# One transformer block with adaptive norms, two attention branches and feed-forward

A Trainium2 kernel in raw Bass, and a series of changes to it. Each change is traced through the code, then its result is given.

The kernel runs one transformer block with hand-written semaphores. The scalar, pool, vector and tensor engines walk the same list `SCHED`, which `schedule()` builds from projection chunks, index scores, top-k rounds and 40 attention units. Weights and activations are split into a high and a low part, and the tensor engine sums three products of these parts in the two PSUM buffers of `pj`. `tile_of` numbers the `pj` tiles in list order and `takers` names the engine that empties each one. `pj_full` counts finished tiles, `pj_act` and `pj_dve` count emptied ones, and `qk_ready` protects the key and query buffers that later heads overwrite.

## The inputs

The reference program's inputs, by name, type and shape:

~~~text
x_prompt: float32 [1, 512, 1024]
x_sample: float32 [1, 64, 1024]
cache_a_k: float32 [1, 1, 256, 2, 64]
cache_a_v: float32 [1, 1, 256, 2, 64]
cache_idx_k: float32 [1, 1, 256, 64]
cache_b_k: float32 [1, 1, 256, 4, 2, 64]
cache_b_v: float32 [1, 1, 256, 4, 128]
c_prompt: float32 [1, 1024]
c_sample: float32 [1, 1024]
w_ada: float32 [1, 1024, 6144]
b_ada: float32 [1, 6144]
g_pre_mix: float32 [1, 1024]
g_post_mix: float32 [1, 1024]
g_pre_ffn: float32 [1, 1024]
g_post_ffn: float32 [1, 1024]
w_in: float32 [1, 1024, 4936]
lam_q1: float32 [1, 64]
lam_k1: float32 [1, 64]
lam_q2: float32 [1, 64]
lam_k2: float32 [1, 64]
w_o_a: float32 [1, 512, 1024]
w_o_b: float32 [1, 512, 1024]
w_out: float32 [1, 1024, 1024]
w_gate: float32 [1, 1024, 2816]
w_up: float32 [1, 1024, 2816]
w_down: float32 [1, 2816, 1024]
~~~

## The kernel

This version passes the check below. Parts that the changes do not touch are left out, as marked.

~~~python
import math
from contextlib import ExitStack
import numpy as np
import concourse.bass as bass
from concourse import mybir
F32 = mybir.dt.float32
F32R = mybir.dt.float32r
ALU = mybir.AluOpType
ACT = mybir.ActivationFunctionType
AX = mybir.AxisListType
P = 128
D = 1024
KC = D // P
NS, NP_ = 64, 512
T = NS + NP_
HALF = T // 2
PAST = 256
KEYS = PAST + T
HD = 64
FF = 2816
FC = FF // P
AW, AKV, IQ, IH = 512, 128, 512, 8
BW = 512
TOPK_P, TOPK_S = min(256, NP_ // 4), min(256, (PAST + NS) // 4)
VW = AKV + BW
VWI = VW + IH
VH = VWI // 2
EPS = 1e-6
SCALE = HD ** -0.5
IDX_SCALE = (IH * HD) ** -0.5
LAM_INIT = 0.8 - 0.6 * math.exp(-0.3 * 0)
OUT_OF_REACH = -2e38
TAKEN = -3e38
FAR = 1e30
BLK_DOWN = FC // 2
QCOL = [0] + [NS + P * i for i in range(4)]
KCOL = [0] + [PAST + NS] * 4
NKEY = [PAST + NS, P, 2 * P, 3 * P, 4 * P]
NMOV = [max(n, 256) for n in NKEY]
NBLK = [-(-n // P) for n in NKEY]
VBLK = [0, 3, 3, 3, 3]
QUSE = [NS, P, P, P, P]
ROUNDS = [TOPK_S // 8, 0] + [TOPK_P // 8] * 3
MBOFF = [sum(NKEY[:i]) for i in range(5)]
NG = 8
NU = NG * 5
RING, RAW, RAW0 = 3, 3, 7
C_STAT0 = 5
RING_A, RAW_A = 3, 2
RAW_V = 7
N_ADA, N_ADA0 = 48, 16
GATES = [(name, d) for d in range(KC) for name in ("ga", "gb")]
FILL_B = [("qb", 1), *GATES[0:2], ("kb", 2), ("qb", 2), *GATES[2:4], ("kb", 3), ("qb", 3), *GATES[4:7],
          ("ka", 0), ("qa", 0), *GATES[7:9]]
FILL_A = [("qa", 1), GATES[9], ("qa", 2), GATES[10], ("qa", 3), *GATES[11:16]]
OT_ORDER = (4, 5, 6, 7, 0, 1, 2, 3)
RES_POOL = (2, 5)
RES_DVE = (0, 1, 3, 4, 6, 7)
RES_ORDER = (0, 1, 3, 2, 4, 6, 5, 7)
def plan():
    ch = [("ada", n, q) for n in range(4) for q in range(4)]
    ch += [("ki", 0)] + [("qi", j) for j in range(4)]
    ch += [("kb", 0), ("qb", 0), ("kb", 1)]
    ch += FILL_B + FILL_A
    ch += [("wo", d) for d in range(KC)]
    return ch
CH = plan()
C_OUT = len(CH)
C_GU = C_OUT + KC
C_DN = C_GU + 2 * FC
AT = {c: i for i, c in enumerate(CH)}
ROPES = [c for c in CH if c[0] in ("ki", "qi", "kb", "qb", "ka", "qa")]
ROPE_AT = {c: i for i, c in enumerate(ROPES)}
KTILES = [c for c in ROPES if c[0][0] == "k"]
KT_AT = {c: i for i, c in enumerate(KTILES)}
N_KI = ROPE_AT[("qi", 3)] + 1
def slot(c):
    return (c - C_DN + 1) % RING
def raw_slot(c):
    return (c - N_ADA0) % RAW
def schedule():
    s = []
    def project(c, waiting, values=()):
        s.extend([("part", AT[c], 0, KC)] + [("split", w) for w in waiting] + [("end", AT[c])]
                 + [("vsplit", k) for k in values])
        return [AT[c]]
    last = []
    for c, values in zip(ROPES[:N_KI], ((), (0, 1, 2), (3, 4, 5), (6, 7), ())):
        last = project(c, last, values)
    s += [("split", c) for c in last] + [("vload",)]
    rounds = [(t, r) for t in (4, 3, 2, 0) for r in range(ROUNDS[t])]
    def topk(k):
        nonlocal s, rounds
        s += [("topk",) + r for r in rounds[:k]]
        rounds = rounds[k:]
    for t in (4, 3, 2, 0, 1):
        s += [("v", t)]
        if t != 1:
            s += [("idx", t, h) for h in range(IH)] + [("idxmask", t)]
        topk(5)
    last = project(("kb", 0), [])
    last = project(("qb", 0), last)
    topk(3)
    last = project(("kb", 1), last)
    fill = {u: [] for u in range(NU + 3)}
    def spread(chunks, u, periods):
        stream = [(AT[c], k) for c in chunks for k in range(KC)]
        for i, (c, k) in enumerate(stream):
            fill[u + i * periods // len(stream)] += [("part", c, k, k + 1)] + ([("end", c)] if k == KC - 1 else [])
    spread(FILL_B, 0, 20)
    spread(FILL_A[:2], 20, 4)
    spread(FILL_A[2:], 24, NU + 3 - 24)
    split_in = {u: [] for u in range(NU + 3)}
    split_in[2] = last
    def split_period(c, u):
        name, j = CH[c]
        return min(u + 3, 5 * (4 * (name[1] == "a") + j) - 1)
    for u in range(NU + 3):
        for x in fill[u]:
            if x[0] == "end" and CH[x[1]] in ROPE_AT:
                split_in[split_period(x[1], u)].append(x[1])
    share = [0] * (NU + 3)
    load = [sum(2.0 if CH[c] in KT_AT else 0.8 for c in split_in[u]) for u in range(20)]
    for _ in rounds:
        u = min(range(20), key=lambda u: load[u])
        share[u] += 1
        load[u] += 1.0
    turns = []
    for u in range(NU + 3):
        cut = (len(fill[u]) + 1) // 2
        if u < NU:
            s += [("qk", u)]
        if 0 < u <= NU:
            s += [("comb", u - 1)]
        if 1 < u < NU + 2:
            s += [("tr", u - 2, 0)]
        if u < NU:
            s += [("exp", u)]
        s += [("split", c) for c in split_in[u]]
        if u == 23:
            s += [("bscale",)]
            cut = len(fill[u])
            turns += [("otr", h, 4 + h) for h in range(4)]
        if u in (28, 33, 38):
            turns += [("otr", (u - 28) // 5, (u - 28) // 5)]
        for part, half in ((fill[u][:cut], 0), (fill[u][cut:], 1)):
            for x in part:
                s.append(x)
                if x[0] == "end":
                    s += turns
                    turns = []
            if half == 0:
                if u >= 3:
                    s += [("pv", u - 3)]
            elif 21 < u < NU + 2:
                s += [("tr", u - 2, 1)]
        if u == 22:
            s += [("bnorm",)]
        topk(share[u])
    assert not rounds and not turns
    return s
def sets_before(u):
    return u if u <= 20 else 20 + 2 * (u - 20)
def build(nc, a, o):
    with ExitStack() as ctx:
        base = -(-nc.sbuf_base // 64) * 64
        at = {"x": base}
        def sb(name, shape, dt=F32, where=None):
            n = int(np.prod(shape[1:])) * 4
            off = where
            if where is None:
                off = at["x"]
                at["x"] += -(-n // 32) * 32
            assert off + n <= nc.sbuf_usable_end, name
            return nc.alloc_sbuf_tensor_at(name, shape, dt, offset=off), off + n
        cos, _ = sb("cos", [P, T])
        sin, _ = sb("sin", [P, T])
        off_cos, off_sin = base, base + T * 4
        off_cs = at["x"]
        cstat, _ = sb("cstat", [P, KC * 4 + P - 4], F32R)
        cs4 = cstat[:, 0:KC * 4].rearrange("p (k f) -> p k f", f=4)
        row, _ = sb("row", [P, 512])
        ident, _ = sb("ident", [P, P])
        ones, _ = sb("ones", [P, P])
        ada, _ = sb("ada", [P, 48, 2])
        bada, _ = sb("bada", [P, 48, 2])
        gains, _ = sb("gains", [P, 4, KC])
        gs, _ = sb("gs", [P, 2, KC, 2])
        gg, _ = sb("gg", [P, 2, KC, 2])
        ct, _ = sb("ct", [P, KC, 2])
        cf, _ = sb("cf", [P, KC, 2])
        hmask, _ = sb("hmask", [P, 2])
        wis, _ = sb("wis", [P, 5, IH])
        lam, _ = sb("lam", [P, 3])
        eps, _ = sb("eps", [P, 1])
        nmx, _ = sb("nmx", [P, NU, 2])
        esum, _ = sb("esum", [P, NU, 2])
        rsum, _ = sb("rsum", [P, NU, 2])
        nlr, _ = sb("nlr", [P, 20])
        osq, _ = sb("osq", [P, 20])
        orms, _ = sb("orms", [P, 20])
        top8, _ = sb("top8", [P, 8])
        scratch, _ = sb("scratch", [P, 1])
        t4, _ = sb("t4", [P, 4, 4])
        raw_off = at["x"]
        raw, _ = sb("raw", [P, RAW, 1024])
        rawd, _ = sb("rawd", [P, 2, BLK_DOWN * P], where=raw_off)
        off_whi = at["x"]
        whi, _ = sb("whi", [P, RING, 1024], F32R)
        off_wlo = at["x"]
        wlo, _ = sb("wlo", [P, RING, 1024], F32R)
        off_d = ((RING * 1024 - BLK_DOWN * P) * 4, (RING * 1024 - 2 * BLK_DOWN * P) * 4)
        assert slot(C_DN - 1) == 0 and off_d[0] >= 4096 and off_d[1] >= 0
        dhi = [sb(f"dhi{k}", [P, BLK_DOWN * P], F32R, off_whi + off_d[k])[0] for k in range(2)]
        dlo = [sb(f"dlo{k}", [P, BLK_DOWN * P], F32R, off_wlo + off_d[k])[0] for k in range(2)]
        h_off = at["x"]
        hh, e1 = sb("hh", [P, KC, T], F32R)
        hl, _ = sb("hl", [P, KC, T], F32R)
        ymix, _ = sb("ymix", [P, KC, T], where=h_off)
        xres, _ = sb("xres", [P, KC, T], where=h_off + KC * T * 4)
        A0 = at["x"]
        A1 = A0 + KC * T * 4 * 1 + 2 * FC * T * 4
        assert A1 <= nc.sbuf_usable_end, (A1, nc.sbuf_usable_end)
        qi_h, n = sb("qi_h", [P, 4, T], F32R, A0)
        qi_l, n = sb("qi_l", [P, 4, T], F32R, n)
        oT, _ = sb("oT", [P, KC, T], F32, A0)
        ki, e = sb("ki", [P, 2, 2, KEYS], F32R, n)
        ob, _ = sb("ob", [P, 20, P], F32, n)
        kz0, n = sb("kz0", [P, 2, 2, KEYS], F32R, e)
        kz1, n = sb("kz1", [P, 2, 2, KEYS], F32R, n)
        off_q0 = n
        q0, n = sb("q0", [P, 2, T], F32R, n)
        q1, n = sb("q1", [P, 2, T], F32R, n)
        pt, pe_ = sb("pt", [P, 3, 512], F32, n)
        wv_h, n = sb("wv_h", [P, KC, VWI], F32R, e)
        wv_l, n = sb("wv_l", [P, KC, VWI], F32R, n)
        n = max(n, pe_)
        v_off = n
        vt, n = sb("vt", [P, 7, VWI], F32, n)
        mb, n = sb("mb", [P, MBOFF[4] + NKEY[4]], F32, n)
        e_off = n
        ee, n = sb("ee", [P, 3, 2, 512], F32, n)
        assert v_off + 7 * VWI * 4 + RAW_V * VWI * 4 <= n
        rawv, _ = sb("rawv", [P, RAW_V, VWI], F32, v_off + 7 * VWI * 4)
        z, n = sb("z", [P, T], F32, n)
        zc, n = sb("zc", [P, T], F32, n)
        zs, n = sb("zs", [P, T], F32, n)
        ro, n = sb("ro", [P, 2, KEYS], F32, n)
        on, n = sb("on", [P, P], F32, n)
        gz = [sb("gz0", [P, T], F32, n)[0], sb("gz1", [P, T], F32, A0 + 3 * T * 4)[0]]
        assert n + T * 4 <= nc.sbuf_usable_end, (n, nc.sbuf_usable_end)
        raw0, n = sb("raw0", [P, RAW0, 1024], F32, A0)
        assert n <= e
        sq0, n = sb("sq0", [P, KC, T], F32, e)
        assert n <= v_off
        xt, n = sb("xt", [P, KC, T], F32, v_off)
        lamv, n = sb("lamv", [P, 4, HD], F32, n)
        acc0, n = sb("acc0", [P, T], F32, n)
        hf0, n = sb("hf0", [P, 3, T], F32, n)
        rstd0, n = sb("rstd0", [P, T], F32, n)
        rms0, n = sb("rms0", [P, T], F32, n)
        assert n <= nc.sbuf_usable_end
        mh, n = sb("mh", [P, KC, T], F32R, A0)
        ml, n = sb("ml", [P, KC, T], F32R, n)
        off_oth = n
        oth, n = sb("oth", [P, KC, T], F32R, n)
        assert n <= off_q0
        gate0, n = sb("gate0", [P, 2, T], F32, off_q0)
        otl, n = sb("otl", [P, KC, T], F32R, n)
        mt, n = sb("mt", [P, T], F32, n)
        gate1, n = sb("gate1", [P, 2, T], F32, n)
        gates = (gate0, gate1)
        rawa, n = sb("rawa", [P, RAW_A, 1024], F32, n)
        ahi, n = sb("ahi", [P, RING_A, 1024], F32R, n)
        alo, n = sb("alo", [P, RING_A, 1024], F32R, n)
        x1, _ = sb("x1", [P, KC, T], F32, A0)
        sq1, n = sb("sq1", [P, KC, T], F32, off_oth)
        xr1, n = sb("xr1", [P, KC, T], F32, n)
        hf1, n = sb("hf1", [P, KC, T], F32, n)
        rstd1, n = sb("rstd1", [P, T], F32, n)
        rms1, n = sb("rms1", [P, T], F32, n)
        rstd2, n = sb("rstd2", [P, T], F32, n)
        acc1, _ = sb("acc1", [P, T], F32, off_cos)
        acc2, _ = sb("acc2", [P, T], F32, off_cs)
        fh, n = sb("fh", [P, FC, T], F32R, A0 + KC * T * 4)
        fl, n = sb("fl", [P, FC, T], F32R, n)
        assert n <= A1
        ft, _ = sb("ft", [P, T], F32, off_cos)
        sg, _ = sb("sg", [P, T], F32, off_sin)
        rms3, _ = sb("rms3", [P, T], F32, off_cos)
        sq2, _ = sb("sq2", [P, KC, T], F32, h_off + KC * T * 4)
        rstd3, _ = sb("rstd3", [P, T], F32, off_sin)
        hh2 = nc.alloc_sbuf_tensor_at("hh2", [P, KC, T], F32R, offset=h_off)
        hl2 = nc.alloc_sbuf_tensor_at("hl2", [P, KC, T], F32R, offset=h_off + KC * T * 4)
        g_raw = nc.dram_tensor("g_raw", (KC, P, 2, T), F32, kind="Internal").ap()
        def pb(name, shape):
            return ctx.enter_context(nc.psum_tensor(name, shape, F32))
# ... lines 298 to 301 left out
        def sem(name):
            return ctx.enter_context(nc.semaphore(name))
# ... lines 304 to 310 left out
        down_in = [sem(f"down_in{i}") for i in range(2)]
        cache_in = [sem(f"cache_in{i}") for i in range(len(KTILES))]
        k_out = [sem(f"k_out{i}") for i in range(len(KTILES))]
        vp_out, vs_out = sem("vp_out"), sem("vs_out")
        y_out = sem("y_out")
# ... lines 316 to 352 left out
        SCHED = schedule()
        takers = []
        tile_of = {}
        def tile(who, *names):
            for name in names:
                tile_of[name] = len(takers)
            takers.append(who)
        tile("A", "stat0")
        for s in SCHED:
            if s[0] == "end":
                tile("A", s[1])
            elif s[0] == "v":
                tile("A", ("v", s[1]))
            elif s[0] == "otr":
                tile("D", ("otr", s[2]))
        tile("D", ("otr", 3))
        for d in range(KC):
            tile("D", ("ob", d))
            tile("D", ("oa", d))
        T_OUT = len(takers)
        takers += ["A"] * KC
        tile_of["stat1"] = len(takers); takers.append("A")
        tile_of["stat2"] = len(takers); takers.append("A")
        T_GU = len(takers)
        takers += ["A", "D"] * FC
        T_DN = len(takers)
        takers += ["A"] * KC
        tile_of["stat3"] = len(takers); takers.append("A")
        def full(n):
            return n + 1
        def taken(n, who):
            return takers[:n + 1].count(who)
        def pj_free(pe, n):
            if n >= 2:
                who = takers[n - 2]
                pe.wait_ge(pj_act if who == "A" else pj_dve, taken(n - 2, who))
        SPANS = ((1, 0, NS), (0, NS, T))
        HALF_SPANS = (((1, 0, NS), (0, NS, HALF)), ((0, HALF, T),))
        def two(ap):
            return ap.rearrange("p (a b) -> p a b", a=2)
        def pj_view(n):
            return pj[n % 2][:, :, 0:HALF]
        def lo_count(c):
            return c + 1 - N_ADA0
        def wait_lo(eng, c):
            if c < N_ADA0:
                eng.wait_ge(w_lo_dve, c + 1)
            else:
                eng.wait_ge(w_lo, lo_count(c))
        def wait_raw(eng, c):
            if c < N_ADA0:
                eng.wait_ge(raw0_in[c % RAW0], 16 * (c // RAW0 + 1))
            else:
                eng.wait_ge(raw_in[raw_slot(c)], 16 * ((c - N_ADA0) // RAW + 1))
        def raw_of(c):
            return raw0[:, c % RAW0, :] if c < N_ADA0 else raw[:, raw_slot(c), :]
        def wait_used(eng, c, turns=None, chunks=0):
            if c >= C_DN:
                d, k = divmod(c - C_DN, 2)
# ... lines 412 to 424 left out
            else:
                tile = tile_of[c]
            eng.wait_ge(pj_full, full(tile) if turns is None else turns * chunks + full(tile))
        def slot_free(eng, c):
            if c >= RING:
                wait_used(eng, c - RING)
        def wait_x1(eng, n, kc):
            if kc in RES_POOL:
                eng.wait_ge(x1_pool, n * len(RES_POOL) + RES_POOL.index(kc) + 1)
            else:
                eng.wait_ge(x1_dve, n * len(RES_DVE) + RES_DVE.index(kc) + 1)
        def half_turn(eng):
            eng.tensor_tensor(zs[:, :], zs[:, :], sin[:, :], ALU.mult).then_inc(zs_ready, 1)
        def kz_of(c):
            name, j = c
            return ki if name == "ki" else (kz1 if name == "kb" and j % 2 else kz0)
        def q_of(c):
            name, j = c
            if name == "qi":
                return qi_h[:, j, :], qi_l[:, j, :]
            t = q1 if j % 2 else q0
            return t[:, 0, :], t[:, 1, :]
        def q_scale(c):
            return 1.0 if c[0] == "qi" else -SCALE
        def rope_dst_free(eng, c):
            name, j = c
            if name == "kb":
                if j < 2:
                    eng.wait_ge(pj_full, full(tile_of[("v", 1)]))
                else:
                    eng.wait_ge(qk_ready, 5 * (j - 1))
            elif name == "qb":
                if j >= 2:
                    eng.wait_ge(qk_ready, 5 * (j - 1))
            elif name == "ka":
                eng.wait_ge(qk_ready, 15)
            elif name == "qa":
                eng.wait_ge(qk_ready, 5 * (3 + j))
        def unit(u):
            g, i = divmod(u, 5)
            return g, 4 - i, g < 4
        def last_rope(g):
            return ROPE_AT[("qb", g)] if g < 4 else ROPE_AT[("qa", g - 4)]
        block = ctx.enter_context(nc.Block())
        @block.sync
        def _(sp):
# ... lines 471 to 484 left out
            def load_v(k):
                if k >= RAW_V:
                    sp.wait_ge(wv_lo, k - RAW_V + 1)
                sp.dma_start(rawv[:, k % RAW_V, :], a["w_v"][k]).then_inc(rawv_in[k % RAW_V], 16)
            def load_ada(k):
                if k >= RAW_A:
                    sp.wait_ge(a_lo, k - RAW_A + 1)
                if k < N_ADA - N_ADA0:
                    sp.dma_start(rawa[:, k % RAW_A, :], a["w_ada"][N_ADA0 + k]).then_inc(rawa_in[k % RAW_A], 16)
            def load_gates(d):
                if d >= 2:
                    sp.wait_ge(m_ready, d - 1)
                sp.dma_start(gates[d % 2][:, :, :], g_raw[d]).then_inc(g_in[d % 2], 16)
# ... lines 498 to 516 left out
            for c in range(N_ADA0 + 3, C_OUT + 10):
# ... lines 518 to 528 left out
                if i == 0:
                    sp.wait_ge(pt_used, sets_before(NU))
                    for out_sem in (vp_out, vs_out, *k_out):
                        sp.wait_ge(out_sem, 16)
# ... lines 533 to 538 left out
                if i >= 0:
# ... lines 540 to 542 left out
                    if 1 <= i < KC - 1:
                        load_gates(i + 1)
                if c - 2 > AT[KTILES[0]] and c - 2 < C_OUT and CH[c - 2] in KT_AT:
                    load_keys(CH[c - 2])
            wait_used(sp, AT[("gb", KC - 1)])
# ... lines 548 to 574 left out
        def _(act):
            def hi(c):
                wait_raw(act, c)
                slot_free(act, c)
                act.activation(whi[:, slot(c), :], raw_of(c), ACT.Copy).then_inc(w_hi, 1)
            def hi_v(k):
                act.wait_ge(rawv_in[k % RAW_V], 16 * (k // RAW_V + 1))
                act.activation(wv_h[:, k, :], rawv[:, k % RAW_V, :], ACT.Copy).then_inc(wv_hi, 1)
# ... lines 583 to 592 left out
            def rows(n):
                act.wait_ge(ada_used, 4 * (n + 1))
                if n:
                    act.wait_ge(ada_cols, n)
                act.activation(row[0:4, :], lg[0:4, n % 2, :], ACT.Copy).then_inc(ada_sb, 1)
            def rms(tile, dst, n):
                act.wait_ge(pj_full, full(tile))
                act.wait_ge(consts, 3)
                act.activation(two(dst[:, :]), pj_view(tile), ACT.Sqrt, bias=eps[:, 0:1], scale=1.0 / D)\
                   .then_inc(pj_act, 1)
# ... lines 603 to 641 left out
            def gate_evac(name, d):
                n, i = tile_of[AT[(name, d)]], GATES.index((name, d))
                act.wait_ge(pj_full, full(n))
                if i >= 2:
# ... lines 646 to 649 left out
            def gate(d):
                act.wait_ge(g_in[d % 2], 16 * (d // 2 + 1))
                act.activation(gates[d % 2][:, :, :], gates[d % 2][:, :, :], ACT.Sigmoid).then_inc(gate_ready, 1)
            def squares(u):
                act.wait_ge(o_ready, u + 1)
                if u:
                    act.wait_ge(osq_ready, u)
                act.activation(on[:, :], ob[:, u, :], ACT.Square, accum_out=osq[:, u:u + 1]).then_inc(osq_ready, 1)
            ix = 0
            sets = 0
            for s in SCHED:
                if s[0] == "end":
                    c = s[1]
                    if CH[c] in ROPE_AT:
# ... lines 664 to 688 left out
                elif s[0] == "exp":
                    u = s[1]
                    g, t, diff = unit(u)
                    if u == 0:
                        act.wait_ge(ix_acc, 32)
                    if not diff:
                        act.wait_ge(lg_read, u + 1)
                    act.wait_ge(mx_ready, u + 1)
                    for m in range(2):
                        src = lg[:, m, 0:NKEY[t]] if diff else ee[:, u % 3, m, 0:NKEY[t]]
                        ins = act.activation(ee[:, u % 3, m, 0:NKEY[t]], src, ACT.Exp, bias=nmx[:, u, m:m + 1],
                                             scale=-1.0, accum_out=esum[:, u, m:m + 1])
                        if diff and m == 0:
                            ins.then_inc(lg_read, 1)
                    ins.then_inc(e_ready, 1)
                elif s[0] == "tr" and not (s[2] and s[1] < 20):
                    g, t, diff = unit(s[1])
                    act.wait_ge(tr_ready, sets + 1)
# ... lines 707 to 710 left out
                    sets += 1
                elif s[0] == "pv" and 0 < s[1] < 20:
                    squares(s[1] - 1)
                elif s[0] == "bnorm":
# ... lines 715 to 729 left out
            for kc in OT_ORDER:
                if kc == 3:
                    act.wait_ge(pj_dve, taken(tile_of[("otr", 3)], "D"))
                act.activation(oth[:, kc, :], oT[:, kc, :], ACT.Copy).then_inc(ot_hi, 1)
                if kc in (5, 6, 7):
# ... lines 735 to 750 left out
            def y_tile(n, d, sq):
                act.wait_ge(pj_full, full(n))
                act.activation(two(sq[:, d, :]), pj_view(n), ACT.Square).then_inc(ysq_ready, 1)
                act.activation(two(ymix[:, d, :]), pj_view(n), ACT.Copy).then_inc(pj_act, 1)
            def gained(n, d, h):
                for w, c0, c1 in HALF_SPANS[h]:
                    ins = act.activation(ymix[:, d, c0:c1], pj[n % 2][:, h, c0 - h * HALF:c1 - h * HALF], ACT.Copy,
                                         scale=gg[:, 1, d, w:w + 1])
                return ins
            def f_tile(n, d):
                act.wait_ge(pj_full, full(n))
                act.activation(two(sq2[:, d, :]), pj_view(n), ACT.Square).then_inc(ysq_ready, 1)
                gained(n, d, 0)
                gained(n, d, 1).then_inc(pj_act, 1)
# ... lines 765 to 788 left out
            def hi_down(d, k):
                act.wait_ge(down_in[k], 16 * (d + 1))
                wait_used(act, C_DN + 2 * d + k - 2)
                act.activation(dhi[k][:, :], rawd[:, k, :], ACT.Copy).then_inc(w_hi, 1)
# ... lines 793 to 824 left out
        def _(pool):
# ... lines 826 to 828 left out
            def lo(c):
                wait_raw(pool, c)
                pool.wait_ge(w_hi, c + 1)
                slot_free(pool, c)
                pool.tensor_tensor(wlo[:, slot(c), :], raw_of(c), whi[:, slot(c), :].bitcast(F32), ALU.subtract)\
                    .then_inc(w_lo, 1)
# ... lines 835 to 845 left out
            def modulate(n, sh, xr, hf, kc):
                for w, c0, c1 in SPANS:
                    ins = pool.tensor_scalar(hf[:, c0:c1], xr[:, c0:c1], gs[:, n, kc, w:w + 1], ada[:, sh + kc, w:w + 1],
                                             ALU.mult, ALU.add)
                ins.then_inc(hf_ready, 1)
# ... lines 851 to 858 left out
            for s in SCHED:
                if s[0] == "end":
                    c = s[1]
                    if CH[c] not in ROPE_AT:
                        lo(c + RING)
                    else:
# ... lines 865 to 879 left out
                        lo(c + RING)
                elif s[0] == "v" and s[1] == 1:
                    pool.wait_ge(pj_act, taken(tile_of[("v", 1)], "A"))
                    pool.dma_start(o["v_p"], vt[:, 3:7, 0:VW]).then_inc(vp_out, 16)
# ... lines 884 to 890 left out
            def squares(n, d, acc, sq):
                pool.wait_ge(ysq_ready, n * KC + d + 1)
                if d:
                    pool.wait_ge(acc_ready, (n + 1) * (KC - 1) + d)
                pool.tensor_tensor(acc[:, :], acc[:, :], sq[:, d, :], ALU.add).then_inc(acc_ready, 1)
# ... lines 896 to 903 left out
            def residual():
                pool.wait_ge(y_scaled, KC)
                for i, kc in enumerate(RES_POOL):
                    pool.tensor_tensor(ymix[:, kc, :], ymix[:, kc, :], rstd1[:, :], ALU.mult).then_inc(yr_ready, 1)
                    pool.wait_ge(yr_ready, i + 1)
                    pool.tensor_tensor(x1[:, kc, :], ymix[:, kc, :], xres[:, kc, :], ALU.add).then_inc(x1_pool, 1)
# ... lines 910 to 945 left out
            def lo_down(d, k):
                pool.wait_ge(down_in[k], 16 * (d + 1))
                pool.wait_ge(w_hi, C_DN + 2 * d + k + 1)
                wait_used(pool, C_DN + 2 * d + k - 2)
                pool.tensor_tensor(dlo[k][:, :], rawd[:, k, :], dhi[k][:, :].bitcast(F32), ALU.subtract)\
                    .then_inc(w_lo, 1)
# ... lines 952 to 958 left out
        def _(v):
            chain = [0]
            def link(ins):
                chain[0] += 1
                ins.then_inc(dve, 1)
                v.wait_ge(dve, chain[0])
# ... lines 965 to 967 left out
            def ada_columns(n):
                v.wait_ge(ada_cols, n + 1)
                link(v.tensor_copy(t4[:, :, :], tb[:, 0:16].rearrange("p (a b) -> p a b", a=4)))
                dst = ada[:, 4 * n:4 * n + 4, :]
                link(v.tensor_tensor(dst, t4[:, :, 0:2], t4[:, :, 2:4], ALU.add))
                v.tensor_tensor(dst, dst, bada[:, 4 * n:4 * n + 4, :], ALU.add).then_inc(ada_done, 1)
            def lo(c):
                wait_raw(v, c)
                v.wait_ge(w_hi, c + 1)
                v.tensor_tensor(wlo[:, slot(c), :], raw_of(c), whi[:, slot(c), :].bitcast(F32), ALU.subtract)\
                 .then_inc(w_lo_dve, 1)
# ... lines 979 to 983 left out
            for c in range(N_ADA0):
                if c + RING < N_ADA0:
                    lo(c + RING)
                if c % 4 == 1 and c > 4:
                    ada_columns(c // 4 - 1)
                if c == C_STAT0 - 1:
# ... lines 990 to 993 left out
            def gain_scale(n, sc):
                for w in range(2):
                    v.scalar_tensor_tensor(out=gs[:, n, :, w], in0=ada[:, sc:sc + KC, w], scalar=1.0,
                                           in1=gains[:, 2 * n, :], op0=ALU.add, op1=ALU.mult).then_inc(mod_ready, 1)
            gain_scale(0, KC)
            def modulated_lo(n, hf, hi_, lo_, kc):
                v.wait_ge(h_hi, n * KC + kc + 1)
                v.tensor_tensor(lo_[:, kc, :], hf, hi_[:, kc, :].bitcast(F32), ALU.subtract).then_inc(h_lo, 1)
            for kc in range(KC):
                modulated_lo(0, hf0[:, kc % 3, :], hh, hl, kc)
            def v_lo(k):
                v.wait_ge(rawv_in[k % RAW_V], 16 * (k // RAW_V + 1))
                v.wait_ge(wv_hi, k + 1)
                v.tensor_tensor(wv_l[:, k, :], rawv[:, k % RAW_V, :], wv_h[:, k, :].bitcast(F32), ALU.subtract)\
                 .then_inc(wv_lo, 1)
            def lo_ada(k):
                if k < N_ADA - N_ADA0:
                    v.wait_ge(rawa_in[k % RAW_A], 16 * (k // RAW_A + 1))
                    v.wait_ge(a_hi, k + 1)
                    v.tensor_tensor(alo[:, k % RING_A, :], rawa[:, k % RAW_A, :], ahi[:, k % RING_A, :].bitcast(F32),
                                    ALU.subtract).then_inc(a_lo, 1)
# ... lines 1015 to 1018 left out
            def rope(c):
                r = ROPE_AT[CH[c]]
                v.wait_ge(pj_act, taken(tile_of[c], "A"))
                half_turn(v)
# ... lines 1023 to 1036 left out
            def take_out(j):
                tile = tile_of[("otr", j)]
                v.wait_ge(pj_full, full(tile))
                v.tensor_copy(oT[:, j, NS:T], pj[tile % 2][:, 0, :])
                v.tensor_copy(oT[:, j, 0:NS], pj[tile % 2][:, 1, 0:NS]).then_inc(pj_dve, 1)
            ix = 0
            for s in SCHED:
                if s[0] == "end":
                    if ROPE_AT.get(CH[s[1]], N_KI) < N_KI:
                        rope(s[1])
# ... lines 1047 to 1051 left out
                elif s[0] == "split":
                    rope_lo_part(s[1])
                elif s[0] == "otr":
                    take_out(s[2])
                elif s[0] == "v":
# ... lines 1057 to 1119 left out
                elif s[0] == "pv":
# ... lines 1121 to 1127 left out
                    else:
                        if u == 20:
                            v.wait_ge(pj_full, full(tile_of[("otr", 7)]))
                        for m in range(2):
                            ins = v.tensor_scalar(ob[:, u - 20, m * HD:m * HD + HD], pvb[:, m * P + m * HD:m * P + m * HD + HD],
# ... lines 1133 to 1151 left out
            def gain_gate(n, gt):
                for w in range(2):
                    v.tensor_tensor(gg[:, n, :, w], ada[:, gt * KC:gt * KC + KC, w], gains[:, 2 * n + 1, :],
                                    ALU.mult).then_inc(gg_ready, 1)
# ... lines 1156 to 1164 left out
            for d in range(KC):
                if d and d % 2 == 0:
                    ada_ends(3 + d // 2)
                lo_ada(2 * d + RING_A)
# ... lines 1169 to 1187 left out
            def residual():
                v.wait_ge(y_scaled, KC)
                for i in range(len(RES_DVE) + 1):
                    if i < len(RES_DVE):
                        kc = RES_DVE[i]
                        v.tensor_tensor(ymix[:, kc, :], ymix[:, kc, :], rstd1[:, :], ALU.mult).then_inc(dve, 1)
                        chain[0] += 1
                    if i:
                        kc = RES_DVE[i - 1]
                        v.wait_ge(dve, chain[0] - (1 if i < len(RES_DVE) else 0))
                        v.tensor_tensor(x1[:, kc, :], ymix[:, kc, :], xres[:, kc, :], ALU.add).then_inc(x1_dve, 1)
            v.wait_ge(pj_act, taken(tile_of["stat1"], "A"))
# ... lines 1200 to 1207 left out
            for kc in range(-2, KC):
                if (own := next(turn, None)) is not None:
                    v.tensor_tensor(xr1[:, own, :], x1[:, own, :], rstd2[:, :], ALU.mult).then_inc(xr_dve, 1)
                if kc >= 0:
# ... lines 1212 to 1246 left out
        def _(pe):
# ... lines 1248 to 1250 left out
            def ada_chunk(c):
# ... lines 1252 to 1256 left out
                else:
                    pe.wait_ge(a_lo, c - N_ADA0 + 1)
                    ws = (ahi, alo)
                    s = (c - N_ADA0) % RING_A
                if q == 0 and n == N_ADA0 // 4:
                    pe.wait_ge(e_ready, NU)
                    pe.wait_ge(pt_ready, sets)
                if q == 0 and n >= 2:
                    pe.wait_ge(ada_sb, n - 1)
                for k in range(2):
                    kc = 2 * q + k
                    for part, w in enumerate(ws):
                        ins = mm(lg[:, n % 2, :], cstat[:, 4 * kc:4 * kc + P], w[:, s, k * 512:(k + 1) * 512],
                                 start=(kc == 0 and part == 0), stop=(kc == KC - 1 and part == 1))
                ins.then_inc(ada_used, 1)
            def ada_rows(n):
# ... lines 1273 to 1278 left out
            def stat(tile, blocks_, waits):
                pj_free(pe, tile)
                for i, x in enumerate(blocks_):
                    pe.wait_ge(*waits[i])
                    for h in range(2):
                        ins = mm(pj[tile % 2][:, h, 0:HALF], ones[:, :], x[:, h * HALF:(h + 1) * HALF], start=(i == 0),
                                 stop=(i == len(blocks_) - 1))
                ins.then_inc(pj_full, 1)
            def blocks(c, tile, kcs, xh, xl, first, last):
                for kc in kcs:
                    b = kc * P
                    for w, x in ((whi, xh), (whi, xl), (wlo, xh)):
                        for h in range(2):
                            ins = mm(pj[tile % 2][:, h, 0:HALF], w[:, slot(c), b:b + P], x[:, kc, h * HALF:(h + 1) * HALF],
                                     start=(kc == first and w is whi and x is xh),
                                     stop=(kc == last and w is wlo))
                return ins
            for c in range(N_ADA0):
# ... lines 1297 to 1299 left out
                if c == C_STAT0:
                    stat(tile_of["stat0"], [acc0], [(acc_ready, KC - 1)])
                if c % 4 == 0 and c:
                    ada_rows(c // 4 - 1)
            ada_rows(N_ADA0 // 4 - 1)
            def outputs(src, dst):
                tile = tile_of[("otr", dst)]
                pj_free(pe, tile)
                if dst >= 4:
# ... lines 1309 to 1318 left out
            for s in SCHED:
                if s[0] == "part":
                    c, k0, k1 = s[1], s[2], s[3]
                    if k0 == 0:
                        wait_lo(pe, c)
                        pj_free(pe, tile_of[c])
                    for kc in range(k0, k1):
# ... lines 1326 to 1328 left out
                        if kc == KC - 1:
                            ins.then_inc(pj_full, 1)
                elif s[0] == "otr":
                    outputs(s[1], s[2])
                elif s[0] == "vload":
                    pe.wait_ge(wv_lo, KC)
                elif s[0] == "v":
# ... lines 1336 to 1339 left out
                    for kc in range(KC):
                        for x, w in ((hh, wv_h), (hh, wv_l), (hl, wv_h)):
                            for h in range(2):
                                ins = mm(pj[tile % 2][:, h, 0:VH], x[:, kc, q], w[:, kc, h * VH:(h + 1) * VH],
                                         start=(kc == 0 and w is wv_h and x is hh), stop=(kc == KC - 1 and x is hl))
                    ins.then_inc(pj_full, 1)
                elif s[0] == "idx":
# ... lines 1347 to 1354 left out
                elif s[0] == "qk":
# ... lines 1356 to 1364 left out
                    for m in range(2):
                        if m and u:
                            pe.wait_ge(e_ready if unit(u - 1)[2] else mx_ready, u)
                        ins = logits(pe, lg[:, m, 0:NMOV[t]], qt[:, 0, :], qt[:, 1, :], kt, m, t)
                    ins.then_inc(qk_ready, 1)
                elif s[0] == "tr" and not (s[2] and s[1] < 20):
                    u, m = s[1], s[2]
                    g, t, diff = unit(u)
# ... lines 1373 to 1399 left out
            for d in range(KC):
                if d and d % 2 == 0:
                    ada_rows(3 + d // 2)
                c = AT[("wo", d)]
# ... lines 1404 to 1447 left out
            def down_block(tile, k, b, h):
                kc = BLK_DOWN * k + b
                for w, x in ((dhi, fh), (dhi, fl), (dlo, fh)):
                    ins = mm(pj[tile % 2][:, h, 0:HALF], w[k][:, b * P:(b + 1) * P], x[:, kc, h * HALF:(h + 1) * HALF],
                             start=(kc == 0 and w is dhi and x is fh), stop=(kc == FC - 1 and w is dlo))
                return ins
            def stat_half(h):
# ... lines 1455 to 1460 left out
            for d in range(KC - 1):
                tile = T_DN + d
                pj_free(pe, tile)
                for k in range(2):
                    cc = C_DN + 2 * d + k
                    pe.wait_ge(w_lo, lo_count(cc))
                    if d == 0 and k == 0:
                        pe.wait_ge(f_lo, BLK_DOWN)
                    for b in range(BLK_DOWN):
                        kc = BLK_DOWN * k + b
                        if d == 0 and k:
                            pe.wait_ge(f_lo, kc + 1)
                        for w, x in ((dhi, fh), (dhi, fl), (dlo, fh)):
                            for h in range(2):
                                ins = mm(pj[tile % 2][:, h, 0:HALF], w[k][:, b * P:(b + 1) * P],
                                         x[:, kc, h * HALF:(h + 1) * HALF],
                                         start=(kc == 0 and w is dhi and x is fh), stop=(kc == FC - 1 and w is dlo))
                    ins.then_inc(pj_full if k else down_used, 1)
            tile = T_DN + KC - 1
            pj_free(pe, tile)
            for h in range(2):
                for k in range(2):
                    if h == 0:
                        pe.wait_ge(w_lo, lo_count(C_DN + 2 * (KC - 1) + k))
                    for b in range(BLK_DOWN):
                        ins = down_block(tile, k, b, h)
                        if h == 1 and (k, b) == (0, 4):
                            pj_free(pe, tile_of["stat3"])
                            stat_half(0)
                ins.then_inc(last_full, 1)
            stat_half(1)
def logits(pe, dst, qh, ql, kt, m, t):
    n = NMOV[t]
    q, k = slice(QCOL[t], QCOL[t] + P), slice(KCOL[t], KCOL[t] + n)
    pe.matmul(dst, qh[:, q], kt[:, 0, m, k], start=True, stop=False)
    pe.matmul(dst, ql[:, q], kt[:, 0, m, k], start=False, stop=False)
    return pe.matmul(dst, qh[:, q], kt[:, 1, m, k], start=False, stop=True)
def pair(a, b):
    h = HD // 2
    return [*range(a, a + h), *range(b, b + h), *range(a + h, a + HD), *range(b + h, b + HD)]
C_QA, C_KA, C_VA, C_QI = 0, AW, AW + AKV, AW + 2 * AKV
C_KI = C_QI + IQ
C_WI = C_KI + HD
C_QB = C_WI + IH
C_KB, C_VB = C_QB + BW, C_QB + 2 * BW
C_GA = C_VB + BW
C_GB = C_GA + D
IN_CHUNKS = ([(("ki", 0), pair(C_KI, C_KI))]
             + [(("qi", j), pair(C_QI + 2 * j * HD, C_QI + (2 * j + 1) * HD)) for j in range(4)]
             + [((n, h), pair(b + P * h, b + P * h + HD)) for h in range(4) for n, b in (("kb", C_KB), ("qb", C_QB))]
             + [(("ka", 0), pair(C_KA, C_KA + HD))]
             + [(("qa", j), pair(C_QA + j * HD, C_QA + (j + 4) * HD)) for j in range(4)]
             + [((n, d), list(range(b + P * d, b + P * (d + 1)))) for d in range(KC) for n, b in (("ga", C_GA), ("gb", C_GB))])
W_ROW = {name: i for i, (name, _) in enumerate(IN_CHUNKS)}
S_WO = len(IN_CHUNKS)
W_ROW.update({("wo", d): S_WO + d for d in range(KC)})
S_OUT = S_WO + KC
def kernel(**inputs):
# ... lines 1519 to 1523 left out
    def chunk(w):
        return w.reshape(-1, P, w.shape[1]).transpose(1, 0, 2).reshape(P, -1)
    def columns(v):
        return v.reshape(-1, P).T
# ... lines 1528 to 1546 left out
    own = (_np.arange(P) // half) % 2
    ck = {"ki": [x["cache_idx_k"][0, 0]] * 2, "ka": [x["cache_a_k"][0, 0, :, j] for j in range(2)]}
    caches = []
    for name, j in KTILES:
        a_, b_ = ck[name] if name in ck else [x["cache_b_k"][0, 0, :, j, m] for m in range(2)]
        both = _np.concatenate([a_, b_], axis=1).T
        caches.append(both[pair(0, HD)])
    cv = _np.concatenate([x["cache_a_v"][0, 0].reshape(PAST, AKV), x["cache_b_v"][0, 0].reshape(PAST, BW)], axis=1)
    arrays = {
# ... lines 1556 to 1562 left out
        "cos": _np.tile(cos, (4, 1)), "sin": _np.concatenate([-sin, -sin, sin, sin], axis=0),
# ... lines 1564 to 1568 left out
    a = {k: nc.dram_tensor("in_" + k, v.shape, _mybir.dt.from_np(v.dtype), kind="ExternalInput").ap()
         for k, v in arrays.items()}
    outs = {"yT": (KC, P, T), "kT": (len(KTILES), P, T), "v_p": (P, 4, VW), "v_s": (NS, VW)}
    o = {k: nc.dram_tensor("out_" + k, s, F32, kind="ExternalOutput").ap() for k, s in outs.items()}
    build(nc, a, o)
# ... lines 1574 to 1578 left out
    vs = r["out_v_s"]
    kb = _np.stack([k[KT_AT[("kb", h)]] for h in range(4)], axis=1)
    res = [y[NS:].reshape(1, NP_, D), y[:NS].reshape(1, NS, D)]
    for rows, v in ((slice(NS, T), vp), (slice(0, NS), vs)):
        n = v.shape[0]
        res += [k[KT_AT[("ka", 0)]][rows].reshape(1, 1, n, 2, HD), v[:, :AKV].reshape(1, 1, n, 2, HD),
                k[0][rows][:, :HD].reshape(1, 1, n, HD), kb[rows].reshape(1, 1, n, 4, 2, HD),
                v[:, AKV:].reshape(1, 1, n, 4, 2 * HD)]
    return tuple(_np.ascontiguousarray(t) for t in res)
~~~

## The check

Each version is built for the chip and then run in the instruction-level simulator with its race detector on. The run must end, and the outputs must be finite and agree with the reference within bounds. A version can fail by a data race (a PSUM bank conflict among them), a semaphore race, a deadlock, NaN or inf, wrong values, a read of memory that it has not written, or a refusal by the build. The simulator fills memory that was never written with NaN and refuses most reads of bytes that still belong to an earlier tile.

## Change 1, to the kernel above

~~~diff
--- before.py
+++ after.py
@@ -53,6 +53,7 @@
 FILL_B = [("qb", 1), *GATES[0:2], ("kb", 2), ("qb", 2), *GATES[2:4], ("kb", 3), ("qb", 3), *GATES[4:7],
           ("ka", 0), ("qa", 0), *GATES[7:9]]
 FILL_A = [("qa", 1), GATES[9], ("qa", 2), GATES[10], ("qa", 3), *GATES[11:16]]
+N_FILL_A = 23
 OT_ORDER = (4, 5, 6, 7, 0, 1, 2, 3)
 RES_POOL = (2, 5)
 RES_DVE = (0, 1, 3, 4, 6, 7)
@@ -108,8 +109,7 @@
         for i, (c, k) in enumerate(stream):
             fill[u + i * periods // len(stream)] += [("part", c, k, k + 1)] + ([("end", c)] if k == KC - 1 else [])
     spread(FILL_B, 0, 20)
-    spread(FILL_A[:2], 20, 4)
-    spread(FILL_A[2:], 24, NU + 3 - 24)
+    spread(FILL_A, 20, N_FILL_A)
     split_in = {u: [] for u in range(NU + 3)}
     split_in[2] = last
     def split_period(c, u):
@@ -125,7 +125,6 @@
         u = min(range(20), key=lambda u: load[u])
         share[u] += 1
         load[u] += 1.0
-    turns = []
     for u in range(NU + 3):
         cut = (len(fill[u]) + 1) // 2
         if u < NU:
@@ -140,16 +139,13 @@
         if u == 23:
             s += [("bscale",)]
             cut = len(fill[u])
-            turns += [("otr", h, 4 + h) for h in range(4)]
         if u in (28, 33, 38):
-            turns += [("otr", (u - 28) // 5, (u - 28) // 5)]
+            s += [("otr", (u - 28) // 5, (u - 28) // 5)]
         for part, half in ((fill[u][:cut], 0), (fill[u][cut:], 1)):
-            for x in part:
-                s.append(x)
-                if x[0] == "end":
-                    s += turns
-                    turns = []
+            s += part
             if half == 0:
+                if u == 23:
+                    s += [("otr", h, 4 + h) for h in range(4)]
                 if u >= 3:
                     s += [("pv", u - 3)]
             elif 21 < u < NU + 2:
@@ -157,7 +153,7 @@
         if u == 22:
             s += [("bnorm",)]
         topk(share[u])
-    assert not rounds and not turns
+    assert not rounds
     return s
 def sets_before(u):
     return u if u <= 20 else 20 + 2 * (u - 20)
~~~

The change spreads all of `FILL_A` evenly over 23 periods from period 20, and places the `otr` items at fixed points instead of after the next `"end"`. Two things are to be checked: whether every `("qa", j)` is projected and split before its first `qk`, and whether each chunk's `pj_free` waits only for tiles that the tensor engine issues before that chunk's first `part`.

`spread(FILL_A, 20, N_FILL_A)` puts part i of 80 in period 20 + i*23//80. `("qa", 1)`, `("qa", 2)` and `("qa", 3)` end in periods 22, 26 and 31, split in 24, 29 and 34, and are first read by units 25, 30 and 35. `("qa", 0)` lies in the untouched `FILL_B`. This place holds.

The first three parts of `("gb", 4)` fall in period 22 and its `"end"` in period 24. The four `otr` items stand in period 23. `tile_of` is filled at `"end"`, `"v"` and `"otr"` items: with `("qa", 1)` at n, the `otr` tiles are n+1 to n+4 and `("gb", 4)` is n+5. At its first part `pj_free` looks at n+3, the third tile of taker `"D"`, so `pj_dve` must be 3.

`take_out(6)` waits for `pj_full` of n+3, which the tensor engine issues only behind the part where it stands. `("pv", 19)` follows that part too, so the vector engine stops there. A second fault, n+1 and n+3 overwriting the open `pj[(n + 5) % 2]`, lies behind this wait.

Verdict: it deadlocks.

Result: the version deadlocked.

~~~text
DeadlockException: Deadlock detected!
simulate(): machine quiescent with 18 timeline(s) still parked — deadlock:
  Core 0: DVE waits for PE, PE waits for DVE.
  The program has branches, so an instruction said to be still to come may never run.
  Core 0: DVE is stuck at I-3483 (TensorScalarPtr, kernel.py:1123): pt_used (Sem192) is 19 and must be >= 20. PE I-6290 (Matmult, kernel.py:1392) would add 1, but comes 9 instructions after I-6280, where PE is stuck; 40 more instructions would add to it.
  Core 0: PE is stuck at I-6280 (Matmult, kernel.py:1288): pj_dve (Sem158) is 0 and must be >= 3. DVE I-3518 (TensorCopy, kernel.py:1037) would add 1, but comes 31 instructions after I-3483, where DVE is stuck; 27 more instructions would add to it.
  Core 0:
~~~

## Change 2, to the kernel above

~~~diff
--- before.py
+++ after.py
@@ -50,9 +50,8 @@
 RAW_V = 7
 N_ADA, N_ADA0 = 48, 16
 GATES = [(name, d) for d in range(KC) for name in ("ga", "gb")]
-FILL_B = [("qb", 1), *GATES[0:2], ("kb", 2), ("qb", 2), *GATES[2:4], ("kb", 3), ("qb", 3), *GATES[4:7],
-          ("ka", 0), ("qa", 0), *GATES[7:9]]
-FILL_A = [("qa", 1), GATES[9], ("qa", 2), GATES[10], ("qa", 3), *GATES[11:16]]
+FILL_B = [("qb", 1), ("kb", 2), ("qb", 2), ("kb", 3), ("qb", 3), ("ka", 0), ("qa", 0)]
+FILL_A = [("qa", 1), *GATES[0:2], ("qa", 2), *GATES[2:5], ("qa", 3), *GATES[5:16]]
 OT_ORDER = (4, 5, 6, 7, 0, 1, 2, 3)
 RES_POOL = (2, 5)
 RES_DVE = (0, 1, 3, 4, 6, 7)
@@ -107,9 +106,9 @@
         stream = [(AT[c], k) for c in chunks for k in range(KC)]
         for i, (c, k) in enumerate(stream):
             fill[u + i * periods // len(stream)] += [("part", c, k, k + 1)] + ([("end", c)] if k == KC - 1 else [])
-    spread(FILL_B, 0, 20)
-    spread(FILL_A[:2], 20, 4)
-    spread(FILL_A[2:], 24, NU + 3 - 24)
+    spread(FILL_B, 0, 18)
+    spread(FILL_A[:3], 20, 4)
+    spread(FILL_A[3:], 24, NU + 3 - 24)
     split_in = {u: [] for u in range(NU + 3)}
     split_in[2] = last
     def split_period(c, u):
~~~

The change moves all gate chunks from `FILL_B` into `FILL_A`, spreads `FILL_B` over 18 periods and gives periods 20 to 23 three chunks. Two things are to be checked: whether each rope chunk's `"end"` precedes its `split`, and that its first `qk`, and whether the `qk_ready` counts in `rope_dst_free` can be reached at the new positions before `kz0`, `kz1`, `q0` and `q1` are overwritten.

`spread(FILL_B, 0, 18)` puts part i of 56 in period i*18//56. `("qb", 1)`, `("kb", 2)`, `("qb", 2)`, `("kb", 3)`, `("qb", 3)`, `("ka", 0)` and `("qa", 0)` end in periods 2, 4, 7, 9, 12, 15 and 17. `split_period` gives 4, 7, 9, 12, 14, 18 and 19, and their first units are 5, 10, 10, 15, 15, 20 and 20. `("qa", 1)` to `("qa", 3)` end in 21, 25 and 29, split in 24, 28 and 32, and serve units from 25, 30 and 35. Each end precedes its split, and each split its first `qk`.

`rope_dst_free` asks for 5, 10 and 15 for the pairs of heads 2, 3 and the first `a` pair, then 20, 25 and 30. `("qk", u)` heads period u and adds one, so these counts are issued in periods 4, 9, 14, 19, 24 and 29, none after the matching end. `qk` of unit u needs `e_ready` or `mx_ready` at u, work of unit u-1, so nothing waits on itself. Each count covers the buffer's last reader: 5 covers units 0 to 4 on `kz0` and `q0`, 10 covers units 5 to 9 on `kz1` and `q1`.

Verdict: it passes the check.

Result: the version passed the check.

## Change 3, to the kernel above

~~~diff
--- before.py
+++ after.py
@@ -53,6 +53,7 @@
 FILL_B = [("qb", 1), *GATES[0:2], ("kb", 2), ("qb", 2), *GATES[2:4], ("kb", 3), ("qb", 3), *GATES[4:7],
           ("ka", 0), ("qa", 0), *GATES[7:9]]
 FILL_A = [("qa", 1), GATES[9], ("qa", 2), GATES[10], ("qa", 3), *GATES[11:16]]
+N_FILL_A = 23
 OT_ORDER = (4, 5, 6, 7, 0, 1, 2, 3)
 RES_POOL = (2, 5)
 RES_DVE = (0, 1, 3, 4, 6, 7)
@@ -125,7 +126,6 @@
         u = min(range(20), key=lambda u: load[u])
         share[u] += 1
         load[u] += 1.0
-    turns = []
     for u in range(NU + 3):
         cut = (len(fill[u]) + 1) // 2
         if u < NU:
@@ -140,16 +140,13 @@
         if u == 23:
             s += [("bscale",)]
             cut = len(fill[u])
-            turns += [("otr", h, 4 + h) for h in range(4)]
         if u in (28, 33, 38):
-            turns += [("otr", (u - 28) // 5, (u - 28) // 5)]
+            s += [("otr", (u - 28) // 5, (u - 28) // 5)]
         for part, half in ((fill[u][:cut], 0), (fill[u][cut:], 1)):
-            for x in part:
-                s.append(x)
-                if x[0] == "end":
-                    s += turns
-                    turns = []
+            s += part
             if half == 0:
+                if u == 23:
+                    s += [("otr", h, 4 + h) for h in range(4)]
                 if u >= 3:
                     s += [("pv", u - 3)]
             elif 21 < u < NU + 2:
@@ -157,7 +154,7 @@
         if u == 22:
             s += [("bnorm",)]
         topk(share[u])
-    assert not rounds and not turns
+    assert not rounds
     return s
 def sets_before(u):
     return u if u <= 20 else 20 + 2 * (u - 20)
~~~

The change removes the `turns` list, placing the first four `otr` items after period 23's fill and those of periods 28, 33 and 38 before their fill; `N_FILL_A` is unused. Two things are to be checked: whether an `otr` tile issued between one chunk's parts leaves that chunk's `pj` buffer and `pj_free` wait valid, and whether no chunk is open when the four `otr` tiles start.

`spread(FILL_A[2:], 24, NU + 3 - 24)` puts part i of 64 in period 24 + i*19//64. Period 28 begins at i = 14, inside `GATES[10]` (8 to 15), and period 33 at i = 31, inside `GATES[11]` (24 to 31). Period 38 begins at i = 48, a chunk's first part. So one `otr` tile falls inside each of two open chunks. With the chunk before at n, `tile_of` makes the `otr` tile n+1 and the open chunk n+2. The open sum stays in `pj[n % 2]` and the `otr` tile uses the other buffer. `pj_free` for n+2 asks only for tile n, issued before the chunk's first part, and `pj_full` rises in number order.

`fill[23]` is parts 4 to 7 of `("gb", 4)` and its `"end"`, and `cut = len(fill[u])` puts all five ahead of the four `otr` items. No chunk is open. `("otr", 4)` and `("otr", 5)` wait for tiles of taker `"A"`, already issued. `("otr", 6)` and `("otr", 7)` need `pj_dve` at 1 and 2, from `take_out(4)` and `take_out(5)`, which precede `("pv", 20)` on the vector engine.

Verdict: it passes the check.

Result: the version passed the check.

## Change 4, on top of change 2

~~~diff
--- before.py
+++ after.py
@@ -50,8 +50,9 @@
 RAW_V = 7
 N_ADA, N_ADA0 = 48, 16
 GATES = [(name, d) for d in range(KC) for name in ("ga", "gb")]
-FILL_B = [("qb", 1), ("kb", 2), ("qb", 2), ("kb", 3), ("qb", 3), ("ka", 0), ("qa", 0)]
-FILL_A = [("qa", 1), *GATES[0:2], ("qa", 2), *GATES[2:5], ("qa", 3), *GATES[5:16]]
+FILL_B = [("qb", 1), *GATES[0:2], ("kb", 2), ("qb", 2), *GATES[2:4], ("kb", 3), ("qb", 3), *GATES[4:7],
+          ("ka", 0), ("qa", 0), *GATES[7:9]]
+FILL_A = [("qa", 1), GATES[9], ("qa", 2), GATES[10], ("qa", 3), *GATES[11:16]]
 OT_ORDER = (4, 5, 6, 7, 0, 1, 2, 3)
 RES_POOL = (2, 5)
 RES_DVE = (0, 1, 3, 4, 6, 7)
~~~

The change interleaves the gate chunks with the rope chunks in `FILL_B` and `FILL_A` again, keeping the 18-period and three-chunk spreads. Two things are to be checked: whether the `qk_ready` counts that `rope_dst_free` asks for `("kb", 3)` and `("qa", 2)` can be reached while those chunks wait, and whether the four `otr` tiles fall between chunks and ahead of `("pv", 20)`.

`spread(FILL_B, 0, 18)` now puts part i of 128 in period i*18//128, so `("kb", 3)` ends in period 8, and `split_period` gives 11. `rope_dst_free` asks for 10, reached by `("qk", 9)` at the head of period 9, between the two. That `qk` needs `e_ready` at 9, and `("exp", 8)` stands ahead of the fill of period 8. `("qa", 2)` is the third chunk of `FILL_A[:3]`: it ends in period 23 and splits in 26. It asks for 25, reached by `("qk", 24)` at the head of period 24. Both counts come while the chunk waits for its split, and both cover the last readers, units 5 to 9 on `kz1` and 20 to 24 on `q0`.

`fill[23]` holds parts 2 to 7 of `("qa", 2)` and its `"end"`; `cut = len(fill[u])` keeps them in the first half. `s += turns` follows that `"end"`, so no chunk is open, and `("pv", 20)` comes after. `pj_free` asks for `GATES[9]`, `("qa", 2)`, then `pj_dve` at 1 and 2. The vector engine's `take_out(4)` and `take_out(5)` stand before its own `("pv", 20)`, so `("otr", 7)` is issued.

Verdict: it passes the check.

Result: the version passed the check.
